# A change to a kernel

A Trainium2 kernel in raw Bass for eight cores. Each change is traced through the code before it is run; then its result is given, and at the end why.

## The inputs

From the reference program:

~~~python
D_MODEL = 2048
BATCH = 4
SEQ = 2048
DEPTH = 2
DEC_BATCH = 32
DEC_SEQ = 1
PAST_LEN = 16384
PAGE_SIZE = 128
N_HEADS = 16
KV_HEADS = 4
HEAD_DIM = 64
GROUP = N_HEADS // KV_HEADS
ATTN_W = N_HEADS * HEAD_DIM
KV_W = KV_HEADS * HEAD_DIM
WINDOW = 128
ATTN_SCALE = HEAD_DIM ** -0.5
NEG_INF = -1e30
N_BUCKETS = 32
MAX_DISTANCE = 128
CONV_W = D_MODEL // 4
CONV_K = 3
POOL_W = D_MODEL // 4
POOL_WINDOWS = (2, 4, 8, 16)
N_POOL_GROUPS = 4
POOL_GROUP = POOL_W // N_POOL_GROUPS
POOL_PREV = 15
IN_W = ATTN_W + 2 * KV_W + 3 * CONV_W + POOL_W
D_FF = 5632
DEEPNORM_ALPHA = (2 * DEPTH) ** 0.25
DEEPNORM_BETA = (8 * DEPTH) ** -0.25
LN_EPS = 1e-5
kernel_name = "hymba_swa_conv_pool_deepnorm_step"
def setup_inputs(seed: int = 0) -> dict:
    key = jax.random.key(seed)
    ks = jax.random.split(key, 24)
    nrm = lambda kk, shape, s=1.0: jax.random.normal(kk, shape, jnp.float32) * s
    wc = min(WINDOW, PAST_LEN)
    return {
        'x_prompt': nrm(ks[0], (BATCH, SEQ, D_MODEL)),
        'x_sample': nrm(ks[1], (DEC_BATCH, DEC_SEQ, D_MODEL)),
        'cache_k': nrm(ks[2], (DEPTH, DEC_BATCH, wc, KV_HEADS, HEAD_DIM)),
        'cache_v': nrm(ks[3], (DEPTH, DEC_BATCH, wc, KV_HEADS, HEAD_DIM)),
        'state_conv': nrm(ks[4], (DEPTH, DEC_BATCH, CONV_K - 1, CONV_W)),
        'state_pool': nrm(ks[5], (DEPTH, DEC_BATCH, POOL_PREV, POOL_W)),
        'state_ffn': nrm(ks[6], (DEPTH, DEC_BATCH, CONV_K - 1, 2 * D_FF)),
        'rel_table': nrm(ks[7], (N_BUCKETS, N_HEADS), 0.5),
        'w_in': nrm(ks[8], (DEPTH, D_MODEL, IN_W), D_MODEL ** -0.5),
        'conv_w': nrm(ks[9], (DEPTH, CONV_K, CONV_W), CONV_K ** -0.5),
        'pool_w': nrm(ks[10], (DEPTH, N_POOL_GROUPS, POOL_GROUP, POOL_GROUP), POOL_GROUP ** -0.5),
        'pool_scale': 1.0 + nrm(ks[11], (DEPTH, POOL_W), 0.1),
        'sinks': nrm(ks[12], (DEPTH, N_HEADS), 0.5),
        'w_o': nrm(ks[13], (DEPTH, D_MODEL, D_MODEL), D_MODEL ** -0.5 * DEEPNORM_BETA),
        'ln1_g': 1.0 + nrm(ks[14], (DEPTH, D_MODEL), 0.02),
        'ln1_b': nrm(ks[15], (DEPTH, D_MODEL), 0.02),
        'w_up': nrm(ks[16], (DEPTH, D_MODEL, 2 * D_FF), D_MODEL ** -0.5),
        'ffn_conv_w': nrm(ks[17], (DEPTH, CONV_K, 2 * D_FF), CONV_K ** -0.5),
        'w_down': nrm(ks[18], (DEPTH, D_FF, D_MODEL), D_FF ** -0.5 * DEEPNORM_BETA),
        'ln2_g': 1.0 + nrm(ks[19], (DEPTH, D_MODEL), 0.02),
        'ln2_b': nrm(ks[20], (DEPTH, D_MODEL), 0.02),
    }
~~~

## The kernel

This version passes the check below. Parts that the changes do not touch are left out, as marked.

~~~python
import contextlib
import math
import numpy as np
import concourse.bass as bass
import concourse.mybir as mybir
from concourse.bass_utils import run_bass_kernel_spmd
F32 = mybir.dt.float32
BF16 = mybir.dt.bfloat16
ALU = mybir.AluOpType
AF = mybir.ActivationFunctionType
AX = mybir.AxisListType
D = 2048
NCH = 16
SEQ = 2048
H = 260
NM = 1024
NP = H + NM
NS = 4
NT = NP + NS
INW = 3584
DFF = 5632
NPAIR = DFF // 128
NFT = 2 * NPAIR
WIN = 128
ALPHA = 4.0 ** 0.25
SCALE = 64 ** -0.5
EPS = 1e-5
NEG = -1e30
ATTNW = 1024
JBS = [12, 12, 12, 8]
SLOTS = [list(range(0, 12)), [12, 13, 14, 15, 0, 1, 2, 3, 4, 5, 6, 7],
         [8, 9, 10, 11, 0, 1, 2, 3, 4, 5, 6, 7], [12, 13, 14, 15, 8, 9, 10, 11]]
GRP = [[(128, 512), (512, 896), (896, NT)], [(256, 512), (512, 896), (896, NT)]]
XGR = [(0, 512), (512, 896), (896, NT)]
XLD = [(128, 512), (512, 896), (896, NT), (0, 128)]
XW = NT - 128
NSLOT = 4
class _Ins:
    __slots__ = ("eng", "fn", "deps", "dma", "sig", "val", "semi", "pos", "fsz")
    def __init__(self, eng, fn, dma):
        self.eng = eng
        self.fn = fn
        self.deps = set()
        self.dma = dma
        self.sig = False
        self.val = 0
        self.semi = -1
        self.pos = 0
        self.fsz = 0
class _Rec:
    def __getattr__(self, name):
        return lambda *a, **k: (name, a, k)
_REC = _Rec()
class Prog:
    ENGS = ("pe", "act", "dve", "pool", "sp")
    NDMA = 8
    def __init__(self, nc):
        self.nc = nc
        self.ins = []
        self.lastw = {}
        self.readers = {}
        self.dma_n = {e: 0 for e in self.ENGS}
        self.dma_hist = {e: [] for e in self.ENGS}
        self.npos = {e: 0 for e in self.ENGS}
    def add(self, eng, fn, reads=(), writes=(), dma=False):
        idx = len(self.ins)
        ins = _Ins(eng, fn(_REC), dma)
        psr = [r for r in reads if isinstance(r, tuple) and r[0] == "ps"]
        if psr:
            writes = list(writes) + psr
        for r in reads:
            w = self.lastw.get(r)
            if w is not None:
                ins.deps.add(w)
        for r in writes:
            w = self.lastw.get(r)
            if w is not None:
                ins.deps.add(w)
            rl = self.readers.get(r)
            if rl:
                ins.deps.update(rl)
        for r in reads:
            self.readers.setdefault(r, []).append(idx)
        for r in writes:
            self.lastw[r] = idx
            self.readers[r] = []
        if dma:
            n = self.dma_n[eng]
            self.dma_n[eng] = n + 1
            ins.semi = n % self.NDMA
            ins.val = 16 * (n // self.NDMA + 1)
            hist = self.dma_hist[eng]
            if n >= self.NDMA:
                ins.deps.add(hist[n - self.NDMA])
            hist.append(idx)
        ins.deps.discard(idx)
        ins.pos = self.npos[eng]
        self.npos[eng] += 1
        try:
            o_ = ins.fn[2].get("out")
            ins.fsz = o_.free_size() if o_ is not None else ins.fn[1][0].free_size()
        except Exception:
            ins.fsz = 0
        self.ins.append(ins)
        return idx
    def pe(self, fn, reads=(), writes=()):
        return self.add("pe", fn, reads, writes)
    def act(self, fn, reads=(), writes=()):
        return self.add("act", fn, reads, writes)
    def dve(self, fn, reads=(), writes=()):
        return self.add("dve", fn, reads, writes)
    def dma(self, eng, fn, reads=(), writes=()):
        return self.add(eng, fn, reads, writes, dma=True)
    def emit(self, final_eng="sp"):
# ... lines 115 to 125 left out
        def self_hazard(ins, p):
            if ins.eng not in ("dve", "act", "pool") or p.dma or p.eng != ins.eng:
                return False
            return True
# ... lines 130 to 143 left out
        with contextlib.ExitStack() as st:
            esem = {e: st.enter_context(nc.semaphore(f"es_{e}")) for e in self.ENGS}
            dsem = {
                e: [st.enter_context(nc.semaphore(f"ds_{e}{i}")) for i in range(self.NDMA)]
# ... lines 148 to 151 left out
            def run(engname, engobj):
                waited = {}
                for ins in per_eng[engname]:
# ... lines 155 to 165 left out
                    for key, v in need.items():
                        if waited.get(key, 0) >= v:
                            continue
                        sem = dsem[key[1]][key[2]] if key[0] == "d" else esem[key[1]]
# ... lines 170 to 198 left out
class Slabs:
    def __init__(self, P, tiles):
        self.P, self.tiles = P, tiles
        self.plan = []
        self.loaded = 0
        self.used = 0
        self.released = 0
    def load_next(self):
# ... lines 207 to 212 left out
        for h, (ap, nk) in enumerate(parts):
            self.P.dma("pool", lambda e, t=t, ap=ap, h=h, nk=nk: e.dma_start(out=t[:, h * 2048:h * 2048 + nk * nc_], in_=ap),
                       writes=[("slab", i % NSLOT, h)])
    def get(self, key):
        i = self.used
        assert self.plan[i][0] == key, (self.plan[i][0], key)
        assert i < self.loaded
        self.used += 1
        _, parts, nc_ = self.plan[i]
        t = self.tiles[i % NSLOT]
        half = parts[0][1]
        def lhs(k, m):
            o = (k // half) * 2048 + (k % half) * nc_ + m * 128
            return t[:, o:o + 128], ("slab", i % NSLOT, k // half)
        def full(k):
            o = (k // half) * 2048 + (k % half) * nc_
            return t[:, o:o + nc_], ("slab", i % NSLOT, k // half)
        lhs.full = full
        return lhs
    def release(self):
        self.released += 1
        if self.loaded < self.released + NSLOT:
            self.load_next()
def build():
    nc = bass.Bass("TRN2", target_bir_lowering=False)
    def din(name, shape, dt=F32):
        return nc.dram_tensor(name, list(shape), dt, kind="ExternalInput").ap()
    def dout(name, shape):
        return nc.dram_tensor(name, list(shape), F32, kind="ExternalOutput").ap()
# ... lines 242 to 244 left out
    ck = din("ck", [2, NS, 128, 256])
    cv = din("cv", [2, NS, 128, 256])
# ... lines 247 to 249 left out
    s_ffn = din("s_ffn", [2, 128, NFT, 8])
    s_ffn1 = din("s_ffn1", [2, NS * 2 * DFF])
# ... lines 252 to 271 left out
    vpo = dout("vpo", [2, 136, 256])
    kso = dout("kso", [2, NS, 127, 256])
    vso = dout("vso", [2, NS, 127, 256])
    convT = dout("convT", [2, 128, 4, 10])
    poolT = dout("poolT", [2, 128, 4, 75])
    ffnT = dout("ffnT", [2, 4, 128, 24, 6])
    ffno = dout("ffno", [2, NS * 2 * DFF])
    spill = nc.dram_tensor("spill", [128, NCH, XW], F32, kind="Internal").ap()
    st = contextlib.ExitStack()
    with st:
        def sb(name, shape, dt=F32):
            return st.enter_context(nc.sbuf_tensor(name, list(shape), dt))
        xT_t = sb("xT", [128, NCH, XW])
        X_t = sb("X", [128, NCH, NT], BF16)
        H_t = sb("H16", [128, 16, XW], BF16)
        slab_t = [sb(f"slab{i}", [128, 4096], BF16) for i in range(NSLOT)]
        SCW = 420
        NSCR = 6
        scr = [sb(f"scr{i}", [128, SCW]) for i in range(NSCR)]
        s1_t = sb("s1", [128, 392])
        rstd_t = sb("rstd", [128, 392])
        ident_f = sb("ident_f", [128, 128])
        ident_b = sb("ident_b", [128, 128], BF16)
        oned_b = sb("oned_b", [128, 128], BF16)
        oned_f = sb("oned_f", [128, 128])
        eps_t = sb("eps_t", [128, 2])
        lnp_s = sb("lnp_s", [128, NCH, 8])
        lna_s = sb("lna_s", [128, NCH, 8])
        cw_s = sb("cw_s", [128, 4, 6])
        fcw_s = sb("fcw_s", [128, NFT, 6])
        psc_s = sb("psc_s", [128, 4, 2])
        pw_s = sb("pw_s", [128, 8, 128], BF16)
        sk_s = sb("sk_s", [128, 2, 16])
        nsk_s = sb("nsk_s", [128, 2, 16])
        skd_s = sb("skd_s", [64, 4])
        smask = sb("smask_s", [128, 16])
        prat = sb("prat_s", [128, 64])
        stc = sb("stc", [128, 2, 4, 8])
        stp = sb("stp", [128, 2, 4, 60])
        stf = sb("stf", [128, NFT, 8])
        fst = [sb(f"fst{i}", [128, 24, 6]) for i in range(2)]
        cst = sb("cst", [128, 4, 10])
        small = sb("small", [128, 96])
        PSB = [st.enter_context(nc.psum_tensor(f"ps{i}", [128, 512], F32)) for i in range(8)]
        P = Prog(nc)
        SM = Slabs(P, slab_t)
        xT_flat = xT_t[:, :, :].rearrange("p c n -> p (c n)")
        ov = {"off": 0}
        ov_items = []
        def overlay(names, shape, dt=F32):
            per = 1
            for s in shape:
                per *= s
            nby = per * (4 if dt == F32 else 2)
            nby = (nby + 31) // 32 * 32
            o = ov["off"]
            ov["off"] = o + nby
            assert ov["off"] <= NCH * XW * 4, ov["off"]
            ov_items.append((o, o + nby, list(names)))
            v = xT_flat[:, o // 4:(o + nby) // 4]
            if dt != F32:
                v = v.bitcast(dt)
            v = v[:, 0:per]
            if len(shape) == 1:
                return v
            letters = "abcdef"[:len(shape)]
            kw = {ch: s for ch, s in zip(letters, shape)}
            return v.rearrange("p (" + " ".join(letters) + ") -> p " + " ".join(letters), **kw)
        Gt = overlay([("G", g) for g in range(2)], [16, 256])
        Vt = overlay([("V", b) for b in range(11)], [11, 256], BF16)
        Kt = overlay([("K", c, b) for c in range(2) for b in range(11)], [2, NT], BF16)
        Pt = overlay([("P", u, i) for u in range(2) for i in range(8)], [2, 8, 256], BF16)
        PTt = overlay([("PT", u, a) for u in range(2) for a in range(2)], [2, 2, 2, 4, 128], BF16)
# ... lines 345 to 354 left out
        NOV = 4
        NSA = NSCR + NOV
        SCRA0 = ov["off"]
        scra = [(scr[i][:, :], ("scr", i)) for i in range(NSCR)]
        scra += [(overlay([("scra", i)], [420]), ("scra", i)) for i in range(NOV)]
        pst = overlay([("pst", g) for g in range(4)], [4, 75])
        ctr = {"ps": 0, "scr": 0, "scra": 0, "n": 0, "acc": 0.0, "ratio": 0.0, "ring": 4}
        deferred = []
        side = []
        def ps_next():
            i = ctr["ps"] = (ctr["ps"] + 1) % ctr["ring"]
            return PSB[i], ("ps", i)
        def scr_next():
            i = ctr["scr"] % NSCR
            ctr["scr"] += 1
            return scr[i], ("scr", i)
        def scra_next():
            i = ctr["scra"] % NSA
            ctr["scra"] += 1
            return scra[i]
        def side_step():
            while side:
                try:
                    next(side[0])
                    return
                except StopIteration:
                    side.pop(0)
        def tick():
            ctr["n"] += 1
            while deferred and deferred[0][0] <= ctr["n"]:
                deferred.pop(0)[1]()
            ctr["acc"] += ctr["ratio"]
            while ctr["acc"] >= 1.0:
                ctr["acc"] -= 1.0
                side_step()
        def drain():
            while side:
                side_step()
            ctr["acc"] = 0.0
        def flush():
            while deferred:
                deferred.pop(0)[1]()
        def defer(n, fn):
            deferred.append((ctr["n"] + n, fn))
            deferred.sort(key=lambda t: t[0])
        def blks(lo, hi):
            return range(lo // 128, (hi - 1) // 128 + 1)
        def Xr(c, lo, hi):
            return [("X", c, b) for b in blks(lo, hi)]
        def xTr(c, lo, hi):
            return [("xT", c, b) for b in blks(lo, hi)]
        def Hr(c, lo, hi):
            return [("H", c, b) for b in blks(lo, hi)]
        def Hap(c, lo, hi, p0=0, p1=128):
            return H_t[p0:p1, c, lo - 128:hi - 128]
        def xTap(c, lo, hi):
            return xT_t[:, c, lo - 128:hi - 128]
        def mm(ps, psr, sl, m, ks, rhs, lo, hi):
            nk = len(ks)
            for i, k in enumerate(ks):
                lap, lres = sl(i, m)
                rap, rres = rhs(k, lo, hi)
                P.pe(lambda e, lap=lap, rap=rap, i=i: e.matmul(ps[:, 0:hi - lo], lhsT=lap, rhs=rap, start=(i == 0), stop=(i == nk - 1)),
                     reads=[lres] + rres, writes=[psr])
        def rhsX(k, lo, hi):
            return X_t[:, k, lo:hi], Xr(k, lo, hi)
        def rhsH(k, lo, hi):
            return Hap(k, lo, hi), Hr(k, lo, hi)
        K16 = list(range(16))
        def load(q, dst, src, res):
            P.dma(q, lambda e: e.dma_start(out=dst, in_=src), writes=res)
        def lnv(l, c, which):
            return lnp_s[:, c, l * 4 + which:l * 4 + which + 1]
        def lna(l, c, which):
            return lna_s[:, c, l * 4 + which:l * 4 + which + 1]
        TQ = [0, 1, 2, 3, 4, 5, 6, 7]
        for l in range(2):
            def wi(i):
                return [(w_in[l, i, 0], 8), (w_in[l, i, 1], 8)]
# ... lines 434 to 454 left out
        def load_x(i, c0, c1):
            lo, hi = XLD[i]
            P.dma("pool", lambda e: e.dma_start(out=X_t[:, c0:c1, lo:hi], in_=xg[i][:, c0:c1, :]),
                  writes=[r for c in range(c0, c1) for r in Xr(c, lo, hi)])
# ... lines 459 to 483 left out
        def evict_q(t, ps, psr, lo, hi):
            P.act(lambda e: e.activation(out=Hap(t, lo, hi), in_=ps[:, 0:hi - lo], func=AF.Copy, scale=SCALE),
                  reads=[psr], writes=Hr(t, lo, hi))
        def q_tiles(sl, tiles, lo, hi):
            for i, t in enumerate(tiles):
                ps, psr = ps_next()
                mm(ps, psr, sl, i, K16, rhsX, lo, hi)
                evict_q(t, ps, psr, lo, hi)
                tick()
        HORD = [(2 * hf + jj, ab) for hf in range(2) for jj in range(2) for ab in range(2)]
# ... lines 494 to 541 left out
                def cp(p1, o_ap, i_ap):
                    if ab == 0:
                        P.dve(lambda e: e.tensor_copy(out=o_ap, in_=i_ap), reads=[("ps", 6)], writes=[("PT", u % 2, ab)])
                    else:
                        P.act(lambda e: e.activation(out=o_ap, in_=i_ap, func=AF.Copy), reads=[("ps", 6)], writes=[("PT", u % 2, ab)])
# ... lines 547 to 571 left out
            def pv_out(u):
                gp, q0, nq = units[u]
                P.dve(lambda e: e.tensor_tensor(out=H_t[:, 4 * gp:4 * gp + 4, q0 - 128:q0 - 128 + nq],
                                                in0=PSB[7][:, 0:4 * nq].rearrange("p (j q) -> p j q", j=4),
                                                in1=rden[:, 0:4 * nq].rearrange("p (j q) -> p j q", j=4), op=ALU.mult),
                      reads=[("ps", 7), "rden"], writes=[r for j in range(4) for r in Hr(4 * gp + j, q0, q0 + nq)])
# ... lines 578 to 633 left out
            P.dve(lambda e: e.tensor_copy(out=dPT[:, :], in_=tb[:, 0:64]), reads=[("ps", 6)], writes=["dPT"])
# ... lines 635 to 707 left out
        def pool_tile(l, g, sl, mi):
# ... lines 709 to 711 left out
            for gi, (glo, hi) in enumerate(GRP[l]):
# ... lines 713 to 751 left out
                def fin(cur=cur, curr=curr, a0=a0, a0r=a0r, a=a, m=m, o=o):
                    P.dve(lambda e: e.scalar_tensor_tensor(out=Hap(12 + g, a, a + m), in0=cur[:, o:o + m], scalar=1.0 / wsz, in1=a0[:, o:o + m],
                                                           op0=ALU.mult, op1=ALU.subtract), reads=[curr, a0r], writes=Hr(12 + g, a, a + m))
                def fin2(a=a, m=m):
                    ps2, ps2r = ps_next()
                    P.pe(lambda e: e.matmul(ps2[:, 0:m], lhsT=pw_s[:, l * 4 + g, :], rhs=Hap(12 + g, a, a + m), start=True, stop=True),
                         reads=["pw"] + Hr(12 + g, a, a + m), writes=[ps2r])
                    P.act(lambda e: e.activation(out=Hap(12 + g, a, a + m), in_=ps2[:, 0:m], func=AF.Copy, scale=psc_s[:, g, l:l + 1]),
                          reads=[ps2r, "psc"], writes=Hr(12 + g, a, a + m))
                if hi != NT:
                    defer(2, fin)
                    defer(4, fin2)
                tick()
                if hi == NT:
                    so = 16 + NP - lo
                    P.dve(lambda e: e.tensor_copy(out=pst[:, g, 0:15], in_=a0[:, so - 15:so]), reads=[a0r], writes=[("pst", g)])
# ... lines 768 to 776 left out
                    def fin3(a=a, m=m):
                        fin2(a, m + 4)
                    def fin1(fin=fin, a0=a0, a0r=a0r, a=a, m=m, so=so, ws_=ws_, wsr=wsr):
                        fin()
                        P.dve(lambda e: e.scalar_tensor_tensor(out=Hap(12 + g, NP, NT), in0=ws_, scalar=1.0 / wsz, in1=a0[:, so:so + 4], op0=ALU.mult, op1=ALU.subtract),
                              reads=[a0r, wsr], writes=Hr(12 + g, NP, NT))
                    defer(2, fin1)
                    defer(4, fin3)
        def ln_group(l, which, gi, lag, final):
            lo, hi = GRP[l][gi]
            n = hi - lo
            bm = 4 + 2 * (gi % 2)
            bs = bm + 1
            yield
            yield
            while lag:
                lag.pop(0)()
            P.pe(lambda e: e.matmul(PSB[bm][:, 0:n], lhsT=oned_f[:, :], rhs=s1_t[:, 0:n], start=True, stop=True),
                 reads=["s1", "oned_f"], writes=[("ps", bm)])
            ms, msr = scr_next()
            P.act(lambda e: e.activation(out=ms[:, 0:n], in_=PSB[bm][:, 0:n], func=AF.Square), reads=[("ps", bm)], writes=[msr])
            P.dve(lambda e: e.tensor_tensor(out=ms[:, 0:n], in0=PSB[bs][:, 0:n], in1=ms[:, 0:n], op=ALU.subtract), reads=[("ps", bs), msr], writes=[msr])
            P.act(lambda e: e.activation(out=ms[:, 0:n], in_=ms[:, 0:n], func=AF.Ln, bias=eps_t[:, 0:1]), reads=[msr, "eps"], writes=[msr])
            P.act(lambda e: e.activation(out=rstd_t[:, 0:n], in_=ms[:, 0:n], func=AF.Exp, scale=-0.5), reads=[msr], writes=["rstd"])
            P.act(lambda e: e.activation(out=PSB[bs][:, 0:n], in_=rstd_t[:, 0:n], func=AF.Copy), reads=["rstd"], writes=[("ps", bs)])
            yield
            def sub(c):
                P.dve(lambda e: e.tensor_tensor(out=xTap(c, lo, hi), in0=xTap(c, lo, hi), in1=PSB[bm][:, 0:n], op=ALU.subtract),
                      reads=([("ps", bm)] if c in (0, 15) else []) + xTr(c, lo, hi), writes=xTr(c, lo, hi))
            def mul(c):
                if c % 2 == 1:
                    P.add("pool", lambda e: e.tensor_tensor(out=xTap(c, lo, hi), in0=xTap(c, lo, hi), in1=rstd_t[:, 0:n], op=ALU.mult),
                          reads=["rstd"] + xTr(c, lo, hi), writes=xTr(c, lo, hi))
                else:
                    P.dve(lambda e: e.tensor_tensor(out=xTap(c, lo, hi), in0=xTap(c, lo, hi), in1=PSB[bs][:, 0:n], op=ALU.mult),
                          reads=([("ps", bs)] if c in (0, 14) else []) + xTr(c, lo, hi), writes=xTr(c, lo, hi))
            def aff(c):
                if final:
                    P.act(lambda e: e.activation(out=xTap(c, lo, hi), in_=xTap(c, lo, hi), func=AF.Identity, scale=lnv(l, c, which), bias=lnv(l, c, which + 1)),
                          reads=["lnp"] + xTr(c, lo, hi), writes=xTr(c, lo, hi))
                else:
                    P.act(lambda e: e.activation(out=X_t[:, c, lo:hi], in_=xTap(c, lo, hi), func=AF.Identity, scale=lnv(l, c, which), bias=lnv(l, c, which + 1)),
                          reads=["lnp"] + xTr(c, lo, hi), writes=Xr(c, lo, hi))
            order = [1, 0, 3, 2, 5, 4, 7, 6, 9, 8, 11, 10, 13, 12, 15, 14]
            sub(order[0])
            affq = []
            for i, c in enumerate(order):
                if i + 1 < 16:
                    sub(order[i + 1])
                mul(c)
                affq.append(c)
                if len(affq) > 2:
                    aff(affq.pop(0))
                if final and i % 4 == 3 and i > 3:
                    store_y(i // 4 - 1, lo, hi)
                yield
            while affq:
                aff(affq.pop(0))
            if final:
                store_y(3, lo, hi)
            elif which == 2:
                a = max(lo, GRP[1][0][0])
                P.dma("sp", lambda e: e.dma_start(out=spill[:, :, a - 128:hi - 128], in_=xT_t[:, :, a - 128:hi - 128]),
                      reads=[r for c in range(16) for r in xTr(c, a, hi)], writes=[("spill", b) for b in blks(a, hi)])
        def store_y(q, lo, hi):
            a = max(lo, H)
            P.dma("sp", lambda e: e.dma_start(out=yT[:, 4 * q:4 * q + 4, a - H:hi - H], in_=xT_t[:, 4 * q:4 * q + 4, a - 128:hi - 128]),
                  reads=[r for c in range(4 * q, 4 * q + 4) for r in xTr(c, a, hi)], writes=[("o_y", lo, q)])
        def dense_ln(l, which, keys, ks, evac, final, ratio):
            sls = [SM.get(k) for k in keys]
            ng = len(GRP[l])
            for gi, (lo, hi) in enumerate(GRP[l]):
                n = hi - lo
                bs = 5 + 2 * (gi % 2)
                lag = []
                for m in range(16):
                    ps, psr = ps_next()
                    mm(ps, psr, sls[m // 4], m % 4, ks, rhsH, lo, hi)
                    if gi == ng - 1 and m % 4 == 3:
                        SM.release()
                    evac(m, ps, psr, lo, hi)
                    sq, sqr = scr_next()
                    sqb = sq[:, :].bitcast(BF16)
                    P.act(lambda e, sqb=sqb, m=m, lo=lo, hi=hi, n=n: e.activation(out=sqb[:, 0:n], in_=xTap(m, lo, hi), func=AF.Square),
                          reads=xTr(m, lo, hi), writes=[sqr])
                    def ssm(sqb=sqb, sqr=sqr, m=m, n=n, bs=bs, lo=lo, hi=hi):
                        P.pe(lambda e: e.matmul(PSB[bs][:, 0:n], lhsT=oned_b[:, :], rhs=sqb[:, 0:n], start=(m == 0), stop=(m == 15)),
                             reads=[sqr, "oned_b"], writes=[("ps", bs)])
                        if m == 1:
                            P.add("pool", lambda e: e.tensor_tensor(out=s1_t[:, 0:n], in0=xTap(0, lo, hi), in1=xTap(1, lo, hi), op=ALU.add),
                                  reads=xTr(0, lo, hi) + xTr(1, lo, hi), writes=["s1"])
                        elif m > 1:
                            P.add("pool", lambda e: e.tensor_tensor(out=s1_t[:, 0:n], in0=s1_t[:, 0:n], in1=xTap(m, lo, hi), op=ALU.add),
                                  reads=["s1"] + xTr(m, lo, hi), writes=["s1"])
                    lag.append(ssm)
                    if len(lag) > 2:
                        lag.pop(0)()
                    tick()
                if gi < ng - 1:
                    drain()
                    ctr["ratio"] = ratio
                side.append(ln_group(l, which, gi, lag, final))
                if gi == ng - 1:
                    while len(side) > 1:
                        side_step()
        def up(l, b, jj, sl, gi):
            pair = sum(JBS[:b]) + jj
            slot = SLOTS[b][jj]
            lo, hi = GRP[l][gi]
            glo = lo - 2
            m = min(hi, NP) - lo
            cvp = []
            for hv in range(2):
                tix = pair + hv * NPAIR
                fw = [fcw_s[:, tix, l * 3 + k:l * 3 + k + 1] for k in range(3)]
                ps, psr = ps_next()
                mm(ps, psr, sl, hv, K16, rhsX, glo, hi)
                if glo <= H - 4 and H <= hi:
                    o = H - 4 - glo
                    P.dve(lambda e, ps=ps, o=o: e.tensor_tensor(out=ps[:, o:o + 4], in0=ps[:, o:o + 4], in1=smask[:, 0:4], op=ALU.mult),
                          reads=["smask", psr], writes=[psr])
                cvt, cvr = scr_next()
                P.act(lambda e, cvt=cvt, ps=ps, fw=fw: e.activation(out=cvt[:, 0:m], in_=ps[:, 0:m], func=AF.Copy, scale=fw[0]),
                      reads=[psr, "fcw"], writes=[cvr])
                for k in (1, 2):
                    P.dve(lambda e, cvt=cvt, ps=ps, fw=fw, k=k: e.scalar_tensor_tensor(
                        out=cvt[:, 0:m], in0=ps[:, k:k + m], scalar=fw[k], in1=cvt[:, 0:m], op0=ALU.mult, op1=ALU.add),
                        reads=[psr, "fcw", cvr], writes=[cvr])
                if hi == NT:
                    so = NP - glo
                    fi = jj + hv * JBS[b]
                    P.act(lambda e, ps=ps, so=so, fi=fi: e.activation(out=fst[b % 2][:, fi, 0:6], in_=ps[:, so - 2:so + 4], func=AF.Copy),
                          reads=[psr], writes=[("fst", b % 2, fi)])
                cvp.append((cvt, cvr))
                tick()
            (cg, cgr), (cv_, cvr) = cvp
            P.act(lambda e: e.activation(out=cg[:, 0:m], in_=cg[:, 0:m], func=AF.Silu), reads=[cgr], writes=[cgr])
            P.dve(lambda e: e.tensor_tensor(out=Hap(slot, lo, lo + m), in0=cg[:, 0:m], in1=cv_[:, 0:m], op=ALU.mult),
                  reads=[cgr, cvr], writes=Hr(slot, lo, lo + m))
        def sample_ffn(l, b):
            JB = JBS[b]
# ... lines 918 to 930 left out
                P.dve(lambda e, c_=c_, sv=sv, wv=wv: e.tensor_tensor(out=c_, in0=sv[:, :, 0, :], in1=wv[0], op=ALU.mult), reads=["stf", "fcw"], writes=[str_])
                P.dve(lambda e, t_=t_, sv=sv, wv=wv: e.tensor_tensor(out=t_, in0=sv[:, :, 1, :], in1=wv[1], op=ALU.mult), reads=["stf", "fcw"], writes=[str_])
# ... lines 933 to 948 left out
        def layer(l):
            R0 = GRP[l][0][0]
            G = GRP[l]
            allov = [r for it in ov_items for r in it[2]]
            allxT = [("xT", c, b) for c in range(16) for b in range(1, 11)]
            def aux_loads():
                gate = Xr(15, 0, 128) if l == 0 else []
                def gload(dst, src, res):
                    P.dma("sp", lambda e: e.dma_start(out=dst, in_=src), reads=gate, writes=res)
                gload(Gt[:, 0:8, :], gtab[:, 0:8, :], [("G", 0)])
                gload(dtab[0:64, :], dtab_d, ["dtab"])
                load("pool", kmask[:, :], kmask_d, ["kmask"])
                load("pool", kcT[:, :, :, :], ckT[l], [("kcT", s) for s in range(NS)])
                load("pool", veff[:, :, :], cvk[l], [("veff", s) for s in range(NS)])
                P.dve(lambda e: e.memset(onerow[:, :], 1.0), writes=["onerow"])
                if l == 0:
                    load("pool", pw_s[:, :, :], pool_w, ["pw"])
                    gload(cw_s[:, :, :], conv_w, ["cw"])
                    gload(psc_s[:, :, :], pool_scale, ["psc"])
                    gload(stc[:, :, :, :], s_conv, ["stc"])
                    gload(stp[:, :, :, :], s_pool, ["stp"])
                gload(Gt[:, 8:16, :], gtab[:, 8:16, :], [("G", 1)])
                if l == 0:
                    gload(lnp_s[:, :, :], lnp, ["lnp"])
                    gload(fcw_s[:, :, :], ffn_cw, ["fcw"])
                gload(stf[:, :, :], s_ffn[l], ["stf"])
                for s in range(NS):
                    P.dma("sp", lambda e, s=s: e.dma_start(out=kso[l, s], in_=ck[l, s, 1:128, :]), writes=[("o_ks", l, s)])
                    P.dma("sp", lambda e, s=s: e.dma_start(out=vso[l, s], in_=cv[l, s, 1:128, :]), writes=[("o_vs", l, s)])
                P.dma("sp", lambda e: e.dma_start(out=ffno[l], in_=s_ffn1[l]), writes=[("o_ffno", l)])
            nfirst = 2 if l == 0 else 4
            qs = [SM.get(("in", l, i)) for i in range(nfirst)]
            for gi, (lo, hi) in enumerate(G):
                if gi == 2:
                    drain()
                    if l == 1:
                        fence(P, allxT, allov)
                for i in range(nfirst):
                    q_tiles(qs[i], (2 * i, 2 * i + 1), lo, hi)
                    if gi == 2:
                        SM.release()
            aux_loads()
            KG = ([(0, 512)] if l == 0 else [(128, 512)]) + XGR[1:]
            slk = SM.get(("in", l, 4))
            for c in range(2):
                for lo, hi in KG:
# ... lines 995 to 997 left out
                    kr = [("K", c, b) for b in blks(lo, hi)]
                    if hi == NT:
                        kt, ktr = scr_next()
                        P.act(lambda e, kt=kt, ps=ps, n=n: e.activation(out=kt[:, 0:132], in_=ps[:, n - 132:n], func=AF.Copy), reads=[psr], writes=[ktr])
                        P.dma("sp", lambda e, kt=kt, c=c: e.dma_start(out=kpT[l, c], in_=kt[:, 0:132]), reads=[ktr], writes=[("o_kp", l, c)])
                    P.act(lambda e, ps=ps, lo=lo, hi=hi, n=n, c=c: e.activation(out=Kt[:, c, lo:hi], in_=ps[:, 0:n], func=AF.Copy),
                          reads=[psr], writes=kr)
                    tick()
# ... lines 1006 to 1065 left out
            def maybe_reload():
                if not side:
                    while len(reloaded) < SCRA0 // (XW * 4):
                        reload(len(reloaded))
            def pool_pair(i):
                sl = SM.get(("in", l, 12 + i))
                for t in range(2):
                    pool_tile(l, 2 * i + t, sl, t)
                    maybe_reload()
                SM.release()
# ... lines 1076 to 1078 left out
            conv_pair(2)
            drain()
            ctr["ratio"] = 0.0
            flush()
            maybe_reload()
            P.dma("sp", lambda e: e.dma_start(out=convT[l], in_=cst[:, :, :]), reads=[("cst", j) for j in range(4)], writes=[("o_conv", l)])
            P.dma("sp", lambda e: e.dma_start(out=poolT[l], in_=pst[:, :, :]), reads=[("pst", g) for g in range(4)], writes=[("o_pool", l)])
            while len(reloaded) < 16:
                reload(len(reloaded))
            ctr["ring"] = 4
            for i in range(4):
                sl = SM.get(("o", l, 1, i))
                for mi in range(4):
                    m = 4 * i + mi
                    for lo, hi in G:
                        ps, psr = ps_next()
                        mm(ps, psr, sl, mi, list(range(8, 16)), rhsH, lo, hi)
                        sc = ALPHA if l == 0 else lna(0, m, 2)
                        P.dve(lambda e, ps=ps, lo=lo, hi=hi, m=m, sc=sc: e.scalar_tensor_tensor(
                            out=xTap(m, lo, hi), in0=xTap(m, lo, hi), scalar=sc, in1=ps[:, 0:hi - lo], op0=ALU.mult, op1=ALU.add),
                            reads=[psr, "lna"] + xTr(m, lo, hi), writes=xTr(m, lo, hi))
                        tick()
                SM.release()
            def ev_wo2(m, ps, psr, lo, hi):
                if l == 0:
                    P.dve(lambda e: e.tensor_tensor(out=xTap(m, lo, hi), in0=xTap(m, lo, hi), in1=ps[:, 0:hi - lo], op=ALU.add),
                          reads=[psr] + xTr(m, lo, hi), writes=xTr(m, lo, hi))
                else:
                    P.dve(lambda e: e.scalar_tensor_tensor(out=xTap(m, lo, hi), in0=ps[:, 0:hi - lo], scalar=lna(0, m, 3), in1=xTap(m, lo, hi),
                                                           op0=ALU.add, op1=ALU.add), reads=[psr, "lna"] + xTr(m, lo, hi), writes=xTr(m, lo, hi))
            dense_ln(l, 0, [("o", l, 0, i) for i in range(4)], list(range(8)), ev_wo2, False, 1.5)
            pr = 0
            ahead = 0
            for b in range(4):
                jj = ahead
                if b == 0:
                    sls = [SM.get(("up", l, p)) for p in range(3)]
                    ctr["ratio"] = 2.0
                    for gi in range(3):
                        if gi == 2:
                            drain()
                            ctr["ratio"] = 0.0
                        for p in range(3):
                            up(l, 0, p, sls[p], gi)
                            if gi == 2:
                                SM.release()
                    jj = 3
                for p in range(jj, JBS[b]):
                    sl = SM.get(("up", l, pr + p))
                    for gi in range(3):
                        up(l, b, p, sl, gi)
                    SM.release()
                sample_ffn(l, b)
                ahead = 0
                if b < 3:
                    for p in range(2):
                        sl = SM.get(("up", l, pr + JBS[b] + p))
                        for gi in range(3):
                            up(l, b + 1, p, sl, gi)
                        SM.release()
                    ahead = 2
                    for i in range(8):
                        sl = SM.get(("dn", l, b, i))
                        for mi in range(2):
                            m = 2 * i + mi
                            for lo, hi in G:
                                ps, psr = ps_next()
                                mm(ps, psr, sl, mi, SLOTS[b], rhsH, lo, hi)
                                if b == 0:
                                    P.dve(lambda e, ps=ps, lo=lo, hi=hi, m=m: e.scalar_tensor_tensor(
                                        out=xTap(m, lo, hi), in0=xTap(m, lo, hi), scalar=lna(l, m, 0), in1=ps[:, 0:hi - lo], op0=ALU.mult, op1=ALU.add),
                                        reads=[psr, "lna"] + xTr(m, lo, hi), writes=xTr(m, lo, hi))
                                elif b == 1:
                                    P.dve(lambda e, ps=ps, lo=lo, hi=hi, m=m: e.scalar_tensor_tensor(
                                        out=xTap(m, lo, hi), in0=ps[:, 0:hi - lo], scalar=lna(l, m, 1), in1=xTap(m, lo, hi), op0=ALU.add, op1=ALU.add),
                                        reads=[psr, "lna"] + xTr(m, lo, hi), writes=xTr(m, lo, hi))
                                else:
                                    P.dve(lambda e, ps=ps, lo=lo, hi=hi, m=m: e.tensor_tensor(
                                        out=xTap(m, lo, hi), in0=xTap(m, lo, hi), in1=ps[:, 0:hi - lo], op=ALU.add),
                                        reads=[psr] + xTr(m, lo, hi), writes=xTr(m, lo, hi))
                                tick()
                        SM.release()
                pr += JBS[b]
            def ev_dn(m, ps, psr, lo, hi):
                P.dve(lambda e: e.tensor_tensor(out=xTap(m, lo, hi), in0=xTap(m, lo, hi), in1=ps[:, 0:hi - lo], op=ALU.add),
                      reads=[psr] + xTr(m, lo, hi), writes=xTr(m, lo, hi))
            dense_ln(l, 2, [("dl", l, i) for i in range(4)], SLOTS[3], ev_dn, l == 1, 1.5)
            ctr["ratio"] = 2.0
            if l == 1:
                drain()
        layer(0)
        layer(1)
        P.emit()
        build.stats = P.stats
# ... lines 1173 to 1182 left out
_CACHE = {}
def make_in_maps(x_prompt, x_sample, cache_k, cache_v, state_conv, state_pool, state_ffn,
# ... lines 1185 to 1193 left out
    bias = rel_table[bucket]
    ii = np.arange(128)[:, None]
    jj = np.arange(256)[None, :]
# ... lines 1197 to 1199 left out
    gt = np.where(valid[:, :, None], bias[np.clip(dist, 0, WIN - 1)], np.float32(NEG)).astype(np.float32)
# ... lines 1201 to 1216 left out
    def chan(a):
        return np.ascontiguousarray(a.reshape(a.shape[0], -1, 128).transpose(2, 1, 0))
# ... lines 1219 to 1227 left out
    GB, GC, HH, PI = 12, 16, 20, 24
# ... lines 1229 to 1287 left out
        for i, (lo, hi) in enumerate(XLD):
# ... lines 1289 to 1340 left out
def kernel(**inputs):
    if "nc" not in _CACHE:
        _CACHE["nc"] = build()
    nc = _CACHE["nc"]
    in_maps = make_in_maps(**inputs)
    res = run_bass_kernel_spmd(nc, in_maps, core_ids=list(range(8)))
    return assemble(res.results)
~~~

## The check

Each version is built for the chip and then run in the instruction-level simulator with its race detector on. The run must end, and the outputs must be finite and agree with the reference within bounds. A version can fail by a data race, a semaphore race, a deadlock, NaN or inf, wrong values, a read of memory that it has not written, or a refusal by the build. The simulator fills memory that was never written with NaN and refuses most reads of bytes that still belong to an earlier tile. The race detector takes semaphore waits and drains, with what follows from them, as order. Queue order serves between TensorE's matmuls and transposes, except in the row-tile case below; on another engine it does not order a compute instruction's write after an earlier compute instruction's read, whatever the distance. It also counts as data races, when nothing orders them, two engines on one PSUM bank and 32-partition quadrant, reads included; two matmuls from different row tiles of one tiling mode into one bank and quadrant; and two Pool instructions in which different Q7 cores both read or both write the same 16 partitions, the cores being counted from each operand's start partition. A wait on an engine's compute instruction covers its earlier compute instructions. Most reads of SBUF or PSUM bytes last written under another tensor's name are refused, padding included.

## Change 1, to the kernel above

~~~diff
--- before.py
+++ after.py
@@ -35,6 +35,7 @@
 XLD = [(128, 512), (512, 896), (896, NT), (0, 128)]
 XW = NT - 128
 NSLOT = 4
+NFIRST = 4
 class _Ins:
     __slots__ = ("eng", "fn", "deps", "dma", "sig", "val", "semi", "pos", "fsz")
     def __init__(self, eng, fn, dma):
@@ -288,8 +289,6 @@
         SCW = 420
         NSCR = 6
         scr = [sb(f"scr{i}", [128, SCW]) for i in range(NSCR)]
-        s1_t = sb("s1", [128, 392])
-        rstd_t = sb("rstd", [128, 392])
         ident_f = sb("ident_f", [128, 128])
         ident_b = sb("ident_b", [128, 128], BF16)
         oned_b = sb("oned_b", [128, 128], BF16)
@@ -358,7 +357,7 @@
         scra = [(scr[i][:, :], ("scr", i)) for i in range(NSCR)]
         scra += [(overlay([("scra", i)], [420]), ("scra", i)) for i in range(NOV)]
         pst = overlay([("pst", g) for g in range(4)], [4, 75])
-        ctr = {"ps": 0, "scr": 0, "scra": 0, "n": 0, "acc": 0.0, "ratio": 0.0, "ring": 4}
+        ctr = {"ps": 0, "scr": 0, "scra": 0, "n": 0, "acc": 0.0, "ratio": 0.0, "ring": 4, "pool": (1, 3)}
         deferred = []
         side = []
         def ps_next():
@@ -782,34 +781,44 @@
                               reads=[a0r, wsr], writes=Hr(12 + g, NP, NT))
                     defer(2, fin1)
                     defer(4, fin3)
-        def ln_group(l, which, gi, lag, final):
+        def hscr(slot, n):
+            return H_t[:, slot, :].bitcast(F32)[:, 0:n], Hr(slot, 128, NT)
+        def ln_tiles(which, gi, n):
+            sa = (14 if which == 0 else 2) + gi % 2
+            ra = 12 + gi % 2 if which == 0 else (0, 1, 8)[gi]
+            return hscr(sa, n) + hscr(ra, n)
+        def ln_stats(l, which, gi, lag, final):
             lo, hi = GRP[l][gi]
             n = hi - lo
             bm = 4 + 2 * (gi % 2)
             bs = bm + 1
-            yield
-            yield
+            s1, s1r, rstd, rr = ln_tiles(which, gi, n)
             while lag:
                 lag.pop(0)()
-            P.pe(lambda e: e.matmul(PSB[bm][:, 0:n], lhsT=oned_f[:, :], rhs=s1_t[:, 0:n], start=True, stop=True),
-                 reads=["s1", "oned_f"], writes=[("ps", bm)])
-            ms, msr = scr_next()
-            P.act(lambda e: e.activation(out=ms[:, 0:n], in_=PSB[bm][:, 0:n], func=AF.Square), reads=[("ps", bm)], writes=[msr])
-            P.dve(lambda e: e.tensor_tensor(out=ms[:, 0:n], in0=PSB[bs][:, 0:n], in1=ms[:, 0:n], op=ALU.subtract), reads=[("ps", bs), msr], writes=[msr])
-            P.act(lambda e: e.activation(out=ms[:, 0:n], in_=ms[:, 0:n], func=AF.Ln, bias=eps_t[:, 0:1]), reads=[msr, "eps"], writes=[msr])
-            P.act(lambda e: e.activation(out=rstd_t[:, 0:n], in_=ms[:, 0:n], func=AF.Exp, scale=-0.5), reads=[msr], writes=["rstd"])
-            P.act(lambda e: e.activation(out=PSB[bs][:, 0:n], in_=rstd_t[:, 0:n], func=AF.Copy), reads=["rstd"], writes=[("ps", bs)])
-            yield
+            P.pe(lambda e: e.matmul(PSB[bm][:, 0:n], lhsT=oned_f[:, :], rhs=s1, start=True, stop=True),
+                 reads=s1r + ["oned_f"], writes=[("ps", bm)])
+            P.act(lambda e: e.activation(out=rstd, in_=PSB[bm][:, 0:n], func=AF.Square), reads=[("ps", bm)], writes=rr)
+            P.dve(lambda e: e.tensor_tensor(out=rstd, in0=PSB[bs][:, 0:n], in1=rstd, op=ALU.subtract), reads=[("ps", bs)] + rr, writes=rr)
+            P.act(lambda e: e.activation(out=rstd, in_=rstd, func=AF.Ln, bias=eps_t[:, 0:1]), reads=rr + ["eps"], writes=rr)
+            P.act(lambda e: e.activation(out=rstd, in_=rstd, func=AF.Exp, scale=-0.5), reads=rr, writes=rr)
+            P.act(lambda e: e.activation(out=PSB[bs][:, 0:n], in_=rstd, func=AF.Copy), reads=rr, writes=[("ps", bs)])
+            side.append(ln_norm(l, which, gi, final))
+        def ln_norm(l, which, gi, final):
+            lo, hi = GRP[l][gi]
+            n = hi - lo
+            bm = 4 + 2 * (gi % 2)
+            bs = bm + 1
+            _, _, rstd, rr = ln_tiles(which, gi, n)
             def sub(c):
                 P.dve(lambda e: e.tensor_tensor(out=xTap(c, lo, hi), in0=xTap(c, lo, hi), in1=PSB[bm][:, 0:n], op=ALU.subtract),
-                      reads=([("ps", bm)] if c in (0, 15) else []) + xTr(c, lo, hi), writes=xTr(c, lo, hi))
-            def mul(c):
-                if c % 2 == 1:
-                    P.add("pool", lambda e: e.tensor_tensor(out=xTap(c, lo, hi), in0=xTap(c, lo, hi), in1=rstd_t[:, 0:n], op=ALU.mult),
-                          reads=["rstd"] + xTr(c, lo, hi), writes=xTr(c, lo, hi))
+                      reads=[("ps", bm)] + xTr(c, lo, hi), writes=xTr(c, lo, hi))
+            def mul(c, pool):
+                if pool:
+                    P.add("pool", lambda e: e.tensor_tensor(out=xTap(c, lo, hi), in0=xTap(c, lo, hi), in1=rstd, op=ALU.mult),
+                          reads=rr + xTr(c, lo, hi), writes=xTr(c, lo, hi))
                 else:
                     P.dve(lambda e: e.tensor_tensor(out=xTap(c, lo, hi), in0=xTap(c, lo, hi), in1=PSB[bs][:, 0:n], op=ALU.mult),
-                          reads=([("ps", bs)] if c in (0, 14) else []) + xTr(c, lo, hi), writes=xTr(c, lo, hi))
+                          reads=[("ps", bs)] + xTr(c, lo, hi), writes=xTr(c, lo, hi))
             def aff(c):
                 if final:
                     P.act(lambda e: e.activation(out=xTap(c, lo, hi), in_=xTap(c, lo, hi), func=AF.Identity, scale=lnv(l, c, which), bias=lnv(l, c, which + 1)),
@@ -817,18 +826,17 @@
                 else:
                     P.act(lambda e: e.activation(out=X_t[:, c, lo:hi], in_=xTap(c, lo, hi), func=AF.Identity, scale=lnv(l, c, which), bias=lnv(l, c, which + 1)),
                           reads=["lnp"] + xTr(c, lo, hi), writes=Xr(c, lo, hi))
-            order = [1, 0, 3, 2, 5, 4, 7, 6, 9, 8, 11, 10, 13, 12, 15, 14]
-            sub(order[0])
+            sub(0)
             affq = []
-            for i, c in enumerate(order):
-                if i + 1 < 16:
-                    sub(order[i + 1])
-                mul(c)
+            for c in range(16):
+                if c + 1 < 16:
+                    sub(c + 1)
+                mul(c, c % 4 in ctr["pool"])
                 affq.append(c)
                 if len(affq) > 2:
                     aff(affq.pop(0))
-                if final and i % 4 == 3 and i > 3:
-                    store_y(i // 4 - 1, lo, hi)
+                if final and c % 4 == 3 and c > 3:
+                    store_y(c // 4 - 1, lo, hi)
                 yield
             while affq:
                 aff(affq.pop(0))
@@ -842,14 +850,19 @@
             a = max(lo, H)
             P.dma("sp", lambda e: e.dma_start(out=yT[:, 4 * q:4 * q + 4, a - H:hi - H], in_=xT_t[:, 4 * q:4 * q + 4, a - 128:hi - 128]),
                   reads=[r for c in range(4 * q, 4 * q + 4) for r in xTr(c, a, hi)], writes=[("o_y", lo, q)])
-        def dense_ln(l, which, keys, ks, evac, final, ratio):
+        def dense_ln(l, which, keys, ks, evac, final):
             sls = [SM.get(k) for k in keys]
             ng = len(GRP[l])
+            ctr["pool"] = (1,)
             for gi, (lo, hi) in enumerate(GRP[l]):
                 n = hi - lo
                 bs = 5 + 2 * (gi % 2)
+                s1, s1r, _, _ = ln_tiles(which, gi, n)
+                ctr["ratio"] = (0.0, 1.2, 0.7)[gi]
                 lag = []
                 for m in range(16):
+                    if m == 1:
+                        drain()
                     ps, psr = ps_next()
                     mm(ps, psr, sls[m // 4], m % 4, ks, rhsH, lo, hi)
                     if gi == ng - 1 and m % 4 == 3:
@@ -859,26 +872,26 @@
                     sqb = sq[:, :].bitcast(BF16)
                     P.act(lambda e, sqb=sqb, m=m, lo=lo, hi=hi, n=n: e.activation(out=sqb[:, 0:n], in_=xTap(m, lo, hi), func=AF.Square),
                           reads=xTr(m, lo, hi), writes=[sqr])
-                    def ssm(sqb=sqb, sqr=sqr, m=m, n=n, bs=bs, lo=lo, hi=hi):
+                    def ssm(sqb=sqb, sqr=sqr, m=m, n=n, bs=bs, lo=lo, hi=hi, s1=s1, s1r=s1r):
                         P.pe(lambda e: e.matmul(PSB[bs][:, 0:n], lhsT=oned_b[:, :], rhs=sqb[:, 0:n], start=(m == 0), stop=(m == 15)),
                              reads=[sqr, "oned_b"], writes=[("ps", bs)])
                         if m == 1:
-                            P.add("pool", lambda e: e.tensor_tensor(out=s1_t[:, 0:n], in0=xTap(0, lo, hi), in1=xTap(1, lo, hi), op=ALU.add),
-                                  reads=xTr(0, lo, hi) + xTr(1, lo, hi), writes=["s1"])
+                            P.add("pool", lambda e: e.tensor_tensor(out=s1, in0=xTap(0, lo, hi), in1=xTap(1, lo, hi), op=ALU.add),
+                                  reads=xTr(0, lo, hi) + xTr(1, lo, hi), writes=s1r)
                         elif m > 1:
-                            P.add("pool", lambda e: e.tensor_tensor(out=s1_t[:, 0:n], in0=s1_t[:, 0:n], in1=xTap(m, lo, hi), op=ALU.add),
-                                  reads=["s1"] + xTr(m, lo, hi), writes=["s1"])
+                            P.add("pool", lambda e: e.tensor_tensor(out=s1, in0=s1, in1=xTap(m, lo, hi), op=ALU.add),
+                                  reads=s1r + xTr(m, lo, hi), writes=s1r)
                     lag.append(ssm)
                     if len(lag) > 2:
                         lag.pop(0)()
                     tick()
-                if gi < ng - 1:
-                    drain()
-                    ctr["ratio"] = ratio
-                side.append(ln_group(l, which, gi, lag, final))
-                if gi == ng - 1:
-                    while len(side) > 1:
+                if final and gi == ng - 1:
+                    ctr["pool"] = (1, 3)
+                    while side:
                         side_step()
+                    ln_stats(l, which, gi, lag, final)
+                else:
+                    defer(3, lambda gi=gi, lag=lag: ln_stats(l, which, gi, lag, final))
         def up(l, b, jj, sl, gi):
             pair = sum(JBS[:b]) + jj
             slot = SLOTS[b][jj]
@@ -971,14 +984,12 @@
                 if l == 0:
                     gload(lnp_s[:, :, :], lnp, ["lnp"])
                     gload(fcw_s[:, :, :], ffn_cw, ["fcw"])
-                gload(stf[:, :, :], s_ffn[l], ["stf"])
-                for s in range(NS):
-                    P.dma("sp", lambda e, s=s: e.dma_start(out=kso[l, s], in_=ck[l, s, 1:128, :]), writes=[("o_ks", l, s)])
-                    P.dma("sp", lambda e, s=s: e.dma_start(out=vso[l, s], in_=cv[l, s, 1:128, :]), writes=[("o_vs", l, s)])
-                P.dma("sp", lambda e: e.dma_start(out=ffno[l], in_=s_ffn1[l]), writes=[("o_ffno", l)])
             nfirst = 2 if l == 0 else 4
             qs = [SM.get(("in", l, i)) for i in range(nfirst)]
             for gi, (lo, hi) in enumerate(G):
+                if gi == 1:
+                    while len(side) > 1:
+                        side_step()
                 if gi == 2:
                     drain()
                     if l == 1:
@@ -1099,6 +1110,7 @@
                             reads=[psr, "lna"] + xTr(m, lo, hi), writes=xTr(m, lo, hi))
                         tick()
                 SM.release()
+            P.dma("sp", lambda e: e.dma_start(out=stf[:, :, :], in_=s_ffn[l]), writes=["stf"])
             def ev_wo2(m, ps, psr, lo, hi):
                 if l == 0:
                     P.dve(lambda e: e.tensor_tensor(out=xTap(m, lo, hi), in0=xTap(m, lo, hi), in1=ps[:, 0:hi - lo], op=ALU.add),
@@ -1106,23 +1118,28 @@
                 else:
                     P.dve(lambda e: e.scalar_tensor_tensor(out=xTap(m, lo, hi), in0=ps[:, 0:hi - lo], scalar=lna(0, m, 3), in1=xTap(m, lo, hi),
                                                            op0=ALU.add, op1=ALU.add), reads=[psr, "lna"] + xTr(m, lo, hi), writes=xTr(m, lo, hi))
-            dense_ln(l, 0, [("o", l, 0, i) for i in range(4)], list(range(8)), ev_wo2, False, 1.5)
+            dense_ln(l, 0, [("o", l, 0, i) for i in range(4)], list(range(8)), ev_wo2, False)
             pr = 0
             ahead = 0
             for b in range(4):
                 jj = ahead
                 if b == 0:
-                    sls = [SM.get(("up", l, p)) for p in range(3)]
-                    ctr["ratio"] = 2.0
+                    sls = [SM.get(("up", l, p)) for p in range(NFIRST)]
+                    ctr["ratio"] = 1.9
+                    ctr["pool"] = (0, 1, 3)
                     for gi in range(3):
+                        if gi == 1:
+                            while len(side) > 1:
+                                side_step()
+                            ctr["ratio"] = 2.0
                         if gi == 2:
                             drain()
                             ctr["ratio"] = 0.0
-                        for p in range(3):
+                        for p in range(NFIRST):
                             up(l, 0, p, sls[p], gi)
                             if gi == 2:
                                 SM.release()
-                    jj = 3
+                    jj = NFIRST
                 for p in range(jj, JBS[b]):
                     sl = SM.get(("up", l, pr + p))
                     for gi in range(3):
@@ -1158,12 +1175,19 @@
                                         reads=[psr] + xTr(m, lo, hi), writes=xTr(m, lo, hi))
                                 tick()
                         SM.release()
+                if b == 0:
+                    gt = [("fst", 0, 0)]
+                    for s in range(NS):
+                        P.dma("sp", lambda e, s=s: e.dma_start(out=kso[l, s], in_=ck[l, s, 1:128, :]), reads=gt, writes=[("o_ks", l, s)])
+                        P.dma("sp", lambda e, s=s: e.dma_start(out=vso[l, s], in_=cv[l, s, 1:128, :]), reads=gt, writes=[("o_vs", l, s)])
+                    P.dma("sp", lambda e: e.dma_start(out=ffno[l], in_=s_ffn1[l]), reads=gt, writes=[("o_ffno", l)])
                 pr += JBS[b]
             def ev_dn(m, ps, psr, lo, hi):
                 P.dve(lambda e: e.tensor_tensor(out=xTap(m, lo, hi), in0=xTap(m, lo, hi), in1=ps[:, 0:hi - lo], op=ALU.add),
                       reads=[psr] + xTr(m, lo, hi), writes=xTr(m, lo, hi))
-            dense_ln(l, 2, [("dl", l, i) for i in range(4)], SLOTS[3], ev_dn, l == 1, 1.5)
-            ctr["ratio"] = 2.0
+            dense_ln(l, 2, [("dl", l, i) for i in range(4)], SLOTS[3], ev_dn, l == 1)
+            ctr["ratio"] = 1.5
+            ctr["pool"] = (1, 3)
             if l == 1:
                 drain()
         layer(0)
~~~

### Trace

1. The diff, hunk by hunk.
 - `NFIRST = 4` is added.
 - `s1` and `rstd` (392 fp32 each) are removed from SBUF.
 - `ctr["pool"]` is added, and later picks which channels multiply on Pool.
 - `ln_group` is split into `ln_stats`, traced at once, and `ln_norm`, a generator. `hscr` places s1 and rstd in slots of `H_t`. For which=0, s1 is in 14/15 and rstd in 12/13; for which=2, s1 is in 2/3 and rstd in 0/1/8. Banks stay 4..7.
 - `ln_norm` takes channels in natural order and always lists its bank in the reads.
 - `dense_ln` sets ratios 0.0, 1.2, 0.7, drains at m==1, and defers `ln_stats` by 3 ticks.
 - The `stf` load and the kso/vso/ffno copies move from `aux_loads` to later places.
 - Layer start gains a side loop at gi==1. The first up pass uses four slabs and new ratios. Ratio after the which=2 `dense_ln` is 1.5.

2. Operands of `hscr`. XW = 1288-128 = 1160, so one slot holds 1160 bf16, which is 580 fp32. The largest n is 392, so it fits. A slot is 2320 bytes, a multiple of 4, so slots start aligned for fp32. Pool, ScalarE, VectorE and TensorE all read SBUF. The bytes keep the name H16. The resource is `Hr(slot, 128, NT)`, the whole slot, so `add` orders every access in the order of tracing. What remains is whether the order of tracing itself is right.

3. Slots for which=0. The matmuls of `dense_ln` read slots 0..7, and `("o", l, 1, i)` has read 8..15 before it. s1 in 14/15 and rstd in 12/13 are therefore free. Afterwards `up(l, 0, ...)` writes SLOTS[0] = 0..11 only. Slots 12 and 13 are first written by the two `up(l, b + 1, ...)` calls after block 0, behind `drain()` at gi==2. No live statistic is overwritten here.

4. Banks across groups. Group 2 shares banks 4 and 5 with group 0. Its first `ssm` is traced when `lag` exceeds two entries, at m=2; `drain()` at m==1 has then finished the norm of group 0. Group 0's `ln_stats` ran at m=2 of group 1, so its norm was on `side` before that drain. PSUM reads also count as writes in `add`, so bank users are chained.

5. Slots for which=2 inside `dense_ln`. SLOTS[3] = 12..15, 8..11. Slots 0..3 were last read by the block 2 down matmuls. Slot 8 is needed by the matmuls of group 2, and its rstd is written in `ln_stats` of group 2, after all of them. That ordering holds within the function.

6. What runs after `dense_ln(0, 2, ...)`? Layer 1 begins, with nfirst=4, and the first loop body has gi=0, (lo, hi) = (256, 512). `q_tiles` calls `evict_q(t, ...)`, which writes `Hap(t, lo, hi)` for t = 0..7. These are the slots 0..3 that hold s1 and rstd. The question is whether those values are still needed.

7. Tick count for group 1's rstd, slot 1. Let N be the count after m=15 of group 1. `ln_stats` is due at N+3, the tick of m=2 in group 2. `drain()` at m==1 sets acc to 0. With 0.7 per tick, m=1 gives 0.7; m=2 appends `ln_norm` and gives 1.4, the first step (c=0). Through m=15 there are 15 ticks, 10.5 in all: ten steps, c=0..9 done, acc near 0.5.
 Layer 1, ratio 1.5: t=0 evicts into slot 0 (group 0's rstd, finished), then its tick gives about 2.0: one or two steps, c=10 and perhaps 11. Then t=1 traces `evict_q` into `Hap(1, 256, 512)` before its tick. At that point c=12..15 at least are pending.

8. Which bytes? Columns 256..511 of slot 1 lie at bf16 offsets 128..383, so fp32 indices 64..191 of rstd. n is 384, so they are in use. The pending `mul(c, c % 4 in ctr["pool"])` has pool = (1, 3), set after `dense_ln`; c=13 and c=15 therefore read rstd from slot 1 on Pool. Their factor for columns 576..703 is a pair of bf16 q values read as one fp32. The VectorE path takes its copy from PSUM bank 7 and is untouched. Dependencies make Pool wait for the eviction, so there is no race: the wrong data is read in good order.

9. Does a `while len(side) > 1` or `drain()` come in time? The first stands at gi==1, the second at gi==2; both follow all eight q tiles of gi==0. Neither helps.

10. The same for s1 of group 2, slot 2. Its `ln_stats` was deferred by 3 after the last tick M. t=0 ends at M+1, t=1 at M+2. For t=2, `evict_q` writes slot 2 first, then its tick reaches M+3 and runs `ln_stats`. The two lagging `ssm` adds and the mean matmul thus use s1 with fp32 indices 64..191 replaced. The means of columns 960..1087 are wrong.

11. Finite or not? The q values are finite and moderate; as the upper half of an fp32 word they give a finite factor of about their own size, of either sign. Wrong means are small, so the variance stays positive on this data. Columns 576..703 lie within H..NP, so they reach `yT`. A factor with random sign in channels 13 and 15, two of sixteen chunks, is far from rounding size.

12. Remaining places. `stf` is now loaded before the which=0 `dense_ln`, and `sample_ffn` reads it under "stf" later; the earlier layer's readers are in `readers`. The moved copies read ("fst", 0, 0), written by `up` in block 0. Bodies of `sample_ffn` and `load_next` are partly left out. For four first slabs, released equals used there and loaded is released + NSLOT, so `assert i < self.loaded` holds. In the last layer the final branch empties `side`, and `layer` drains; nothing overwrites slots afterwards.

13. Weighing. Every access to the shared slots is ordered by the recorder, so a race is unlikely, and no new wait can cycle since dependencies point backwards. The clobbering of rstd in slot 1 and of s1 in slot 2 at the start of layer 1 follows from the traced order on every schedule. The forecast is finite outputs that differ from the reference.

Verdict before the run: it gives wrong values (chance of passing: 4 in 100).

### Result

The version produced NaN or inf.

~~~text
NonfiniteError: H16 has 21 nan elements, 0.25634765625%
~~~

## Trying a fix

Step 10 found the conflict, step 7 its slot 1 counterpart. 21 of 8192 is 0.25634765625%, likely one 64-by-128 q operand of H16. Step 11 missed that the lagging adds also write fp32 `s1` over q: halves read as bf16 can be NaN. Statistics must finish before layer 1.

~~~diff
--- before.py
+++ after.py
@@ -886,5 +886,5 @@
                         lag.pop(0)()
                     tick()
-                if final and gi == ng - 1:
+                if which == 2 and gi == ng - 1:
                     ctr["pool"] = (1, 3)
                     while side:
~~~

Both layers now finish group 1's `ln_norm` and trace group 2's `ln_stats` before `dense_ln` returns. Slots 0 to 3 then hold nothing that is still needed; only group 2's rstd in slot 8 lives on, and the q tiles write 0 to 7. Slot 8 is released by `drain()` at gi==2. Space and semaphores do not grow, and dependencies still point backwards. The remaining risk is a second fault in a left-out line. Chance of passing: 88 in 100.

The patched version passed the check.

The run confirms that the patch clears the failure on this data; the patched version was not run on a chip. It cures the fault: group 1's norm and group 2's statistics are traced before the first `evict_q` of layer 1. It gives up tracing them in between layer 1's first q tiles. The operand of 64 by 128 is a guess at left-out lines. No run tested slot 1 alone.

## Why change 1 failed

The deciding rule is the code's: `add` orders accesses as they are traced, so when the traced order is wrong, full dependencies keep the wrong order faithfully. `Hr(slot, 128, NT)` protects a slot from races, but not q from a statistic traced after its eviction. Before the change `s1_t` and `rstd_t` were tensors of their own, so late steps on `side` could not meet q. A chip would compute from the same overwritten q (not run).

The trace in hindsight. Step 10 found the collision but followed only one direction: "t=2, `evict_q` writes slot 2 first, then its tick reaches M+3 and runs `ln_stats`". It called s1 damaged and never asked what the same `ssm` writes, `writes=s1r`, do to the q just evicted. The `hscr` bitcast and the later use of slots 0..7 as bf16 q would have shown fp32 sums being read as bf16.

Step 11 argued finiteness only for bf16 pairs read as fp32. Step 13's list of what is clobbered leaves out the q in slot 2, so its forecast of finite outputs is false. Step 8's "read in good order" holds for Pool's reads of rstd.

The second fault, rstd of group 1 in slot 1 overwritten by q while Pool multiplies for c=13 and c=15 are pending, remains sound on the printed lines, though no run shows it separately. In the patched version `while side` finishes those multiplies first.

To carry over. When scratch shares bytes with another owner, list every deferred read and write of it against that owner's reads and writes, and check both directions. Where the dtypes differ, as with fp32 over bf16 here, a bf16 reader of leftover fp32 words can meet NaN even when all fp32 values are finite.
